# A change to a kernel

A Trainium2 kernel in Tile. Each change is traced through the code before it is run; then its result is given, and at the end why.

## The inputs

From the reference program:

~~~python
D_MODEL = 1024
BATCH = 1
SEQ = 1024
DEPTH = 1
N_META = 16
BLOCK = 128
WINDOW = 128
N_PAD = BLOCK - N_META
ROPE_THETA = 10000.0
SWA_HEADS = 8
SWA_KV_HEADS = 2
SWA_HEAD_DIM = 64
MLA_HEADS = 4
MLA_Q_RANK = 256
MLA_KV_RANK = 256
MLA_NOPE_DIM = 128
MLA_ROPE_DIM = 64
MLA_V_DIM = 128
SWA_Q_COLS = SWA_HEADS * SWA_HEAD_DIM
SWA_KV_COLS = SWA_KV_HEADS * SWA_HEAD_DIM
MLA_OUT_COLS = MLA_HEADS * MLA_V_DIM
D_MIX = SWA_Q_COLS + MLA_OUT_COLS
IN_SPLITS = (SWA_Q_COLS, SWA_Q_COLS + SWA_KV_COLS, SWA_Q_COLS + 2 * SWA_KV_COLS,
             SWA_Q_COLS + 2 * SWA_KV_COLS + MLA_Q_RANK,
             SWA_Q_COLS + 2 * SWA_KV_COLS + MLA_Q_RANK + MLA_KV_RANK)
IN_COLS = SWA_Q_COLS + 2 * SWA_KV_COLS + MLA_Q_RANK + MLA_KV_RANK + MLA_ROPE_DIM
N_GROUPS = 4
EXPERTS_PER_GROUP = 8
N_EXPERTS = N_GROUPS * EXPERTS_PER_GROUP
TOP_K = 2
D_EXPERT = 256
LN_EPS = 1e-5
RMS_EPS = 1e-6
ALPHA = (2.0 * DEPTH) ** 0.25
BETA = (8.0 * DEPTH) ** -0.25
NEG = -1e30
~~~

The reference program's inputs, by name, type and shape:

~~~text
x: float32 [1, 1024, 1024]
meta_tokens: float32 [16, 1024]
ln_in_g: float32 [1024]
ln_in_b: float32 [1024]
w_in: float32 [1, 1024, 1344]
swa_sinks: float32 [1, 8]
mla_q_norm_g: float32 [1, 256]
mla_w_uq: float32 [1, 256, 768]
mla_kv_norm_g: float32 [1, 256]
mla_w_ukv: float32 [1, 256, 1024]
swa_out_norm_g: float32 [1, 512]
mla_out_norm_g: float32 [1, 512]
w_o: float32 [1, 1024, 1024]
ln1_g: float32 [1, 1024]
ln1_b: float32 [1, 1024]
moe_w_group: float32 [1, 1024, 4]
moe_b_group: float32 [1, 4]
moe_w_router: float32 [1, 1024, 32]
moe_b_router: float32 [1, 32]
moe_w_gate: float32 [1, 32, 1024, 256]
moe_w_up: float32 [1, 32, 1024, 256]
moe_w_down: float32 [1, 32, 256, 1024]
ln2_g: float32 [1, 1024]
ln2_b: float32 [1, 1024]
~~~

## The kernel

This version passes the check below. Parts that the changes do not touch are left out, as marked.

~~~python
import math
from contextlib import ExitStack
import concourse.bass as bass
import concourse.tile as tile
from concourse import mybir
from concourse._compat import with_exitstack
F32 = mybir.dt.float32
F32R = mybir.dt.float32r
BF16 = mybir.dt.bfloat16
I32 = mybir.dt.int32
AF = mybir.ActivationFunctionType
OP = mybir.AluOpType
AX = mybir.AxisListType
PSUM = bass.MemoryType.PSUM
DRAM = bass.MemoryType.DRAM
D = 1024
NB = 8
NMETA = 16
NE = 32
ALPHA = 2.0 ** 0.25
LN_EPS = 1e-5
RMS_EPS = 1e-6
NEG = -1e30
MLA_SCALE = 192.0 ** -0.5
SWA_SCALE = 0.125
OOB = 1.0e6
C_ID, C_TRI, C_IOTA, C_E32 = 0, 128, 256, 384
C_TOK, C_D4, C_D8, C_WROW = 416, 424, 428, 436
C_END = 437
@with_exitstack
def layer_kernel(ctx, tc, x, meta, cst, rope, lnrows, gcol, small, wr_in, w_in, w_c, w_uq, w_ukv, w_o, w_e, c_bd, c_key, c_mask, out):
    nc = tc.nc
    V, S, G, PE = nc.vector, nc.scalar, nc.gpsimd, nc.tensor
    LD = nc.sync
    def pool(name, side=None, space=None):
        kw = dict(name=name, bufs=1, reuse_waits="tile")
        if side:
            kw["side"] = side
        if space is not None:
            kw["space"] = space
        return tc.tile_pool(**kw)
    keep = ctx.enter_context(pool("keep"))
    dram = ctx.enter_context(tc.tile_pool(name="dram", bufs=1, space=DRAM))
    sm = ctx.enter_context(pool("sm"))
    ctx.enter_context(tc.manual_schedule())
    h_d = dram.tile([NB, 128, D], F32, name="h_d")
    ht_d = dram.tile([NB + 1, 2, 128, 1024], F32, name="ht_d")
    o_d = dram.tile([NB, 128, 2, 1024], F32, name="o_d")
    h1_d = dram.tile([NB * 128, D], F32, name="h1_d")
    y_d = dram.tile([2 * NB * 128, D], F32, name="y_d")
    def st(shape, dt=F32, name="s", bufs=2):
        return sm.tile(shape, dt, name=name, tag=name, bufs=bufs)
    def f32(ap):
        return ap.bitcast(F32)
    def flat(t):
        return t.rearrange("p a b -> p (a b)")
    def copy_v(dst, src):
        V.tensor_copy(dst, src)
    def copy_s(dst, src):
        S.activation(dst, src, AF.Copy)
    def split(hi, lo, src):
        S.activation(hi, src, AF.Copy)
        V.tensor_tensor(lo, src, f32(hi), op=OP.subtract)
    def mm3(ps, a, b, first, last):
        PE.matmul(ps, a[0], b[0], start=first, stop=False)
        PE.matmul(ps, a[1], b[0], start=False, stop=False)
        PE.matmul(ps, a[0], b[1], start=False, stop=last)
    def rsqrt(v, k, E=None):
        E = E or G
# ... lines 70 to 82 left out
    def ln_stats(src, s6, q):
        V.bn_stats(s6[:, q, :], src[:, q * 512:(q + 1) * 512])
    def ln_coef(s6, E=None):
        E = E or G
        mv = st([128, 2], name="mv")
        V.bn_aggr(mv, flat(s6))
        v = st([128, 1], name="lnv")
        E.tensor_scalar(v, mv[:, 1:2], LN_EPS, None, op0=OP.add)
        r = rsqrt(v, 1, E)
        nm = st([128, 1], name="lnm")
        E.tensor_tensor(nm, mv[:, 0:1], r, op=OP.mult)
        E.tensor_scalar(nm, nm, -1.0, None, op0=OP.mult)
        return r, nm
    def ln_apply(dst, src, g, b, r, nm, eng=None):
        for q in range(2):
            c = slice(q * 512, (q + 1) * 512)
            S.activation(dst[:, c], src[:, c], AF.Identity, bias=nm[:, 0:1], scale=r[:, 0:1])
            V.tensor_tensor(dst[:, c], dst[:, c], g[:, c], op=OP.mult)
            (eng or V).tensor_tensor(dst[:, c], dst[:, c], b[:, c], op=OP.add)
    def bc_row(i):
        return bass.AP(tensor=lnrows.tensor, offset=lnrows.offset + i * D, ap=[[0, 128], [1, D]])
    def half_norm(pl, po, rd, nh, hd):
        o = pl.tile([128, nh, hd], F32, name="oh", tag="oh", bufs=1)
        V.tensor_tensor(o, po, rd[:, :, None].to_broadcast([128, nh, hd]), op=OP.mult)
        of = flat(o)
        sq = pl.tile([128, 512], F32, name="osq", tag="cn", bufs=2)
        ss = st([128, 1], name="oss")
        S.activation(sq, of, AF.Square, accum_out=ss)
        ms = st([128, 1], name="oms")
        G.tensor_scalar(ms, ss, 1.0 / 512, RMS_EPS, op0=OP.mult, op1=OP.add)
        return of, rsqrt(ms, 1)
    def half_out(pl, ps, ofr, dst, ntr):
        of, r = ofr
        S.activation(of, of, AF.Copy, scale=r[:, 0:1])
        p = ps.tile([128, 4, 128], F32, name="tr", tag="tr", bufs=ntr)
        for j in range(4):
            PE.transpose(p[:, j, :], of[:, j * 128:(j + 1) * 128], ident)
        oT = pl.tile([128, 4, 2, 128], F32R, name="oT", tag="oT", bufs=1)
        split(oT[:, :, 0, :], oT[:, :, 1, :], p)
        LD.dma_start(dst, f32(oT).rearrange("p a b c -> p (a b c)"))
    def rope_apply(dst, tmp, src, tab, hn, add):
        V.tensor_tensor(dst, src, tab[:, 0, None, :].to_broadcast([128, hn, 64]), op=OP.mult)
        V.tensor_tensor(tmp[:, :, 0:32], src[:, :, 32:64], tab[:, 1, None, 0:32].to_broadcast([128, hn, 32]), op=OP.mult)
        V.tensor_tensor(tmp[:, :, 32:64], src[:, :, 0:32], tab[:, 1, None, 32:64].to_broadcast([128, hn, 32]), op=OP.mult)
        add.tensor_tensor(dst, dst, tmp, op=OP.add)
    a1 = ExitStack()
    wcx = ExitStack()
    pwc = wcx.enter_context(pool("wc", side="right"))
    wch = pwc.tile([128, 8, 512], F32R, name="wch")
    wcl = pwc.tile([128, 8, 512], F32R, name="wcl")
    pw = a1.enter_context(pool("a1w", side="right"))
    pa = a1.enter_context(pool("a1"))
    ps = a1.enter_context(pool("a1p", space=PSUM))
    X = {}
    def load_x(n):
        X[n] = pa.tile([128, D], F32, name="x", tag="x", bufs=3)
        if n < 0:
            V.memset(X[n], 0.0)
            LD.dma_start(X[n][112:128, :], meta)
        else:
            LD.dma_start(X[n], x[n * 128:(n + 1) * 128, :])
    lng = pa.tile([128, D], F32, name="lng")
    lnb = pa.tile([128, D], F32, name="lnb")
# ... lines 146 to 149 left out
    cs = keep.tile([128, C_END], F32, name="cs")
    LD.dma_start(cs, cst)
    ident = cs[:, C_ID:C_ID + 128]
    smalls = keep.tile([128, 8 + 36], F32, name="smalls")
    gc = keep.tile([128, 12], F32, name="gc")
    rp = pa.tile([128, 9, 2, 64], F32, name="rp")
# ... lines 156 to 158 left out
    msk = pa.tile([128, 512], F32, name="msk")
    S.dma_start(msk, c_mask)
    identr = keep.tile([128, 128], F32R, name="identr")
    nsink = keep.tile([128, 8], F32, name="nsink")
    identb = keep.tile([128, 128], BF16, name="identb")
    maskb = keep.tile([128, 128], BF16, name="maskb")
    trib = keep.tile([128, 128], BF16, name="trib")
    onesb = keep.tile([128, 128], BF16, name="onesb")
    gs = keep.tile([128, 2], F32, name="gs")
    krT = keep.tile([128, 2, NMETA + NB * 128], F32R, name="krT")
    cm = keep.tile([128, 2, 2, NMETA], F32R, name="cm")
    def prep_consts():
        V.tensor_copy(identr, ident)
        V.tensor_scalar(nsink, smalls[:, 0:8], -1.0, None, op0=OP.mult)
        V.tensor_copy(identb, ident)
        V.tensor_copy(maskb, msk[:, 128:256])
        V.tensor_copy(trib, cs[:, C_TRI:C_TRI + 128])
        V.memset(onesb, 1.0)
        V.tensor_scalar(gs, gc[:, 0:2], MLA_SCALE, None, op0=OP.mult)
    wh = pw.tile([128, 8, 832], F32R, name="wh")
    wl = pw.tile([128, 8, 832], F32R, name="wl")
    H, HT, U, R, kts, vas, KS, QT, PT1, SM, OH = ({} for _ in range(11))
    banks = [(0, 448), (448, 832)]
    def new_kt(n):
        kts[n] = pa.tile([128, 2, 2, 256], F32R, name="kt", tag="kt", bufs=2)
    def ln_in(n):
        s6 = st([128, 2, 6], name="s6")
        ln_stats(X[n], s6, 0)
        ln_stats(X[n], s6, 1)
        R[n, "ln"] = ln_coef(s6)
    def ln_out(n):
        H[n] = pa.tile([128, D], F32, name="h", tag="h", bufs=2)
        r, nm = R.pop((n, "ln"))
        ln_apply(H[n], X.pop(n), lng, lnb, r, nm)
        if n >= 0:
            LD.dma_start(h_d[n], H[n])
    def h_tr(n):
        h = H.pop(n)
        HT[n] = []
        for q in range(2):
            p = ps.tile([128, 4, 128], F32, name="tr", tag="tr", bufs=3)
            for j in range(4):
                kt = 4 * q + j
                PE.transpose(p[:, j, :], h[:, kt * 128:(kt + 1) * 128], ident)
            ht = pa.tile([128, 2, 4, 128], F32R, name="ht", tag="ht", bufs=4)
            split(ht[:, 0], ht[:, 1], p)
            LD.dma_start(ht_d[n + 1, q], f32(ht).rearrange("p a b c -> p (a b c)"))
            HT[n].append(ht)
    def inproj(n, b, kt0, kt1):
        c0, c1 = banks[b]
        if (n, b) not in U:
            tag = f"u{b}" if n >= 0 else "sc"
            U[n, b] = ps.tile([128, 512], F32, name=tag, tag=tag, bufs=1 if n >= 0 else 2)
        for kt in range(kt0, kt1):
            ht = HT[n][kt // 4]
            mm3(U[n, b][:, 0:c1 - c0], (ht[:, 0, kt % 4, :], ht[:, 1, kt % 4, :]),
                (wh[:, kt, c0:c1], wl[:, kt, c0:c1]), kt == 0, kt == 7)
    def rope_part(n, b):
        if n not in R:
            R[n] = (pa.tile([128, 11, 64], F32, name="r", tag="r", bufs=1),
                    pa.tile([128, 11, 64], F32, name="rt", tag="rt", bufs=1))
        r, t = R[n]
        h0, hn = ((0, 7), (7, 4))[b]
        tab = rp[:, n if n >= 0 else NB]
        src = U[n, b][:, 0:hn * 64].rearrange("p (h d) -> p h d", d=64)
        rope_apply(r[:, h0:h0 + hn, :], t[:, h0:h0 + hn, :], src, tab, hn, G)
        if b == 1:
            vas[n] = pa.tile([128, 128], F32, name="va", tag="va", bufs=3)
            copy_s(vas[n], U[n, 1][:, 256:384])
    def stage_k(n):
        r, _ = R[n]
        ks = pa.tile([128, 3, 2, 2, 64], F32R, name="ks", tag="ks", bufs=1)
        rk = r[:, 8:11, :]
        for d in range(2):
            copy_v(ks[:, :, 0, d, :], rk)
        V.tensor_tensor(ks[:, :, 1, 0, :], rk, f32(ks[:, :, 0, 0, :]), op=OP.subtract)
        V.tensor_tensor(ks[:, :, 1, 1, :], rk, f32(ks[:, :, 0, 0, :]), op=OP.subtract)
        KS[n] = ks
    def tr_k(n):
        ks = KS.pop(n)
        pk = ps.tile([128, 4, 128], F32R, name="tr", tag="tr", bufs=3)
# ... lines 240 to 242 left out
        pr = ps.tile([128, 2, 128], F32R, name="tr", tag="tr", bufs=3)
# ... lines 244 to 258 left out
    def stage_q(n):
        r, _ = R.pop(n)
        qs = pa.tile([128, 8, 2, 64], F32R, name="qs", tag="qs", bufs=1)
        copy_v(qs[:, :, 0, :], r[:, 0:8, :])
        V.tensor_tensor(qs[:, :, 1, :], r[:, 0:8, :], f32(qs[:, :, 0, :]), op=OP.subtract)
        QT[n] = (qs, pa.tile([128, 8, 128], F32R, name="qT", tag="qT", bufs=1))
    def tr_q(n):
        qs, qT = QT[n]
        for q in range(2):
            pq = ps.tile([128, 4, 128], F32R, name="tr", tag="tr", bufs=3)
            for j in range(4):
                PE.transpose(pq[:, j, :], qs[:, 4 * q + j, :, :].rearrange("p a b -> p (a b)"), identr)
            copy_s(qT[:, 4 * q:4 * q + 4, :], f32(pq))
    def swa_scores(n, g):
# ... lines 273 to 277 left out
        pt = pa.tile([128, 4, 256], F32, name="pt", tag="pt", bufs=2)
        PT1[n, g] = pt
        scs = []
        for j2 in range(2):
            sc = ps.tile([128, 2, 256], F32, name="sc", tag="sc", bufs=2)
# ... lines 283 to 298 left out
    def swa_pt(n, g):
# ... lines 300 to 305 left out
        for kb in range(2):
            pp = ps.tile([128, 4, 128], F32, name="tr", tag="tr", bufs=3)
            for j in range(4):
                PE.transpose(pp[:, j, :], pt[:, j, kb * 128:(kb + 1) * 128], ident)
            pT = pa.tile([128, 4, 128], F32, name="pT", tag="pT", bufs=3)
            (copy_s if kb else copy_v)(pT, pp)
            PT1[n, g, "T"].append(pT)
    def swa_pv(n, g):
        if g == 0:
            U[n, "o"] = ps.tile([128, 8, 64], F32, name="po", tag="po", bufs=1)
        po = U[n, "o"]
        pTs = PT1.pop((n, g, "T"))
        for kb in range(2):
            vv = vas[n - 1 + kb]
            for j in range(4):
                PE.matmul(po[:, 4 * g + j, :], pTs[kb][:, j, :], vv[:, g * 64:(g + 1) * 64],
                          start=(kb == 0 and g == 0 and j == 0), stop=(kb == 1), skip_group_check=True)
    def swa_norm(n):
        vas.pop(n - 1)
        OH[n] = half_norm(pa, U.pop((n, "o")), SM[n][4], 8, 64)
    def swa_out(n):
        half_out(pa, ps, OH.pop(n), o_d[n, :, 0, :], 3)
    def wc_load(k):
        raw = pa.tile([128, 1024], F32, name="x", tag="x", bufs=3)
        LD.dma_start(raw, w_c[:, k * 1024:(k + 1) * 1024])
        R["wc", k] = raw
    def wc_split(k):
        split(flat(wch[:, 2 * k:2 * k + 2, :]), flat(wcl[:, 2 * k:2 * k + 2, :]), R.pop(("wc", k)))
    ln_in(0)
    ln_out(0)
    for kt in range(8):
        raw = pa.tile([128, 1024], F32, name="x", tag="x", bufs=3)[:, 0:832]
# ... lines 338 to 350 left out
    zz = pa.tile([128, 112], F32, name="zz")
# ... lines 352 to 415 left out
    pb = a2.enter_context(pool("a2"))
    ps = a2.enter_context(pool("a2p", space=PSUM))
    pc = ExitStack()
    pcp = pc.enter_context(pool("a2c", side="right"))
    uqh = pcp.tile([128, 2, 768], F32R, name="uqh")
    uql = pcp.tile([128, 2, 768], F32R, name="uql")
    ukh = pcp.tile([128, 2, 1024], F32R, name="ukh")
    ukl = pcp.tile([128, 2, 1024], F32R, name="ukl")
    rp2 = pb.tile([128, 8, 2, 64], F32, name="rp2")
    bd = pb.tile([64, 512], F32, name="bd", tag="cn", bufs=2)
    knT = pb.tile([128, 2, 4, NMETA + NB * 128], F32R, name="knT")
    vb = pb.tile([128, NB, 512], F32, name="vb")
    vm = pb.tile([64, 512], F32, name="vm")
    KW = NMETA + NB * 128
    CU, CN, CT = {}, {}, {}
    HT.clear()
    def ht_load(n):
        HT[n] = []
        for q in range(2):
            t = pcp.tile([128, 2, 4, 128], F32R, name="ht2", tag="ht2", bufs=2)
            G.dma_start(t.rearrange("p a b c -> p (a b c)"), ht_d[n + 1, q])
            HT[n].append(t)
    def c_proj(n, q):
        if q == 0:
            CU[n] = ps.tile([128, 512], F32, name="sc", tag="sc", bufs=5)
        c0 = 0 if n >= 0 else 256
        ht = HT[n][q]
        for k in range(4):
            kt = 4 * q + k
            mm3(CU[n][:, c0:512], (ht[:, 0, k, :], ht[:, 1, k, :]), (wch[:, kt, c0:512], wcl[:, kt, c0:512]), kt == 0, kt == 7)
    def cnorm(n):
        cn = pb.tile([128, 512], F32, name="cn", tag="cn", bufs=2)
        u = CU[n]
        j0 = 0 if n >= 0 else 1
        ss = st([128, 2], name="css")
        for j in range(j0, 2):
            S.activation(cn[:, j * 256:(j + 1) * 256], u[:, j * 256:(j + 1) * 256], AF.Square, accum_out=ss[:, j:j + 1])
        if n < 0:
            V.memset(ss[:, 0:1], 1.0)
        ms = st([128, 2], name="cms")
        G.tensor_scalar(ms, ss, 1.0 / 256, RMS_EPS, op0=OP.mult, op1=OP.add)
        CN[n] = cn, rsqrt(ms, 2)
    def cscale(n):
        cn, rr = CN[n]
        u = CU.pop(n)
        for j in range(0 if n >= 0 else 1, 2):
            S.activation(cn[:, j * 256:(j + 1) * 256], u[:, j * 256:(j + 1) * 256], AF.Copy, scale=rr[:, j:j + 1])
    def tr_c(n):
        cn, _ = CN.pop(n)
        j0 = 0 if n >= 0 else 1
        pc = ps.tile([128, 4, 128], F32, name="tr", tag="tr", bufs=2)
        for j in range(2 * j0, 4):
            PE.transpose(pc[:, j, :], cn[:, j * 128:(j + 1) * 128], ident)
        if n >= 0:
            s, j = divmod(n, 2)
            if j == 0:
                CT[s] = pcp.tile([128, 2, 4, 2, 128], F32R, name="ct", tag="ct", bufs=1)
# ... lines 473 to 475 left out
    def kv_nope(s, h0):
        c = CT[s]
        for hd in (h0, h0 + 1):
            p = ps.tile([128, 2, 128], F32, name="sc", tag="sc", bufs=5)
            for kt in range(2):
                mm3(p, (ukh[:, kt, hd * 128:(hd + 1) * 128], ukl[:, kt, hd * 128:(hd + 1) * 128]),
                    (c[:, :, 2 + kt, 0, :], c[:, :, 2 + kt, 1, :]), kt == 0, kt == 1)
            o0 = NMETA + s * 256
            split(knT[:, 0, hd, o0:o0 + 256], knT[:, 1, hd, o0:o0 + 256], flat(p))
    def kv_v(s):
        c = CT[s]
        for j in range(2):
            p = ps.tile([128, 512], F32, name="sc", tag="sc", bufs=5)
            for kt in range(2):
                mm3(p, (c[:, j, 2 + kt, 0, :], c[:, j, 2 + kt, 1, :]),
                    (ukh[:, kt, 512:1024], ukl[:, kt, 512:1024]), kt == 0, kt == 1)
            (copy_v if j else copy_s)(vb[:, 2 * s + j, :], p)
    def kv_meta():
        p = ps.tile([128, 4, NMETA], F32, name="sc", tag="sc", bufs=5)
# ... lines 495 to 499 left out
        cm4 = pb.tile([128, 2, 2, 4, NMETA], F32R, name="cm4")
        for j in range(4):
            copy_v(cm4[:, :, :, j, :], f32(cm))
        p = ps.tile([128, 512], F32, name="sc", tag="sc", bufs=5)
# ... lines 504 to 507 left out
    def q_rope(s):
        c = CT[s]
        qr[s] = pb.tile([128, 2, 4, 128], F32R, name="qr", tag="qr", bufs=2)
        QS[s] = []
        for j in range(2):
            n = 2 * s + j
            p = ps.tile([128, 4, 64], F32, name="sc", tag="sc", bufs=5)
            for kt in range(2):
                mm3(flat(p), (c[:, j, kt, 0, :], c[:, j, kt, 1, :]), (uqh[:, kt, 512:768], uql[:, kt, 512:768]), kt == 0, kt == 1)
            r = pb.tile([128, 4, 64], F32, name="r2", tag="r2", bufs=1)
            t = pb.tile([128, 4, 64], F32, name="t2", tag="t2", bufs=1)
            rope_apply(r, t, p, rp2[:, n], 4, G)
            qs = pb.tile([128, 4, 2, 64], F32R, name="qs2", tag="qs2", bufs=2)
# ... lines 521 to 523 left out
    def q_rope_tr(s):
        for j in range(2):
            pq = ps.tile([128, 4, 128], F32R, name="tr", tag="tr", bufs=2)
            for hd in range(4):
                PE.transpose(pq[:, hd, :], QS[s][j][:, hd, :, :].rearrange("p a b -> p (a b)"), identr)
            copy_s(qr[s][:, j, :, :], f32(pq))
    def q_nope(s, h0):
        c = CT[s]
        if h0 == 0:
            qn[s] = pb.tile([128, 2, 4, 256], F32R, name="qn", tag="qn", bufs=2)
        for hd in (h0, h0 + 1):
            p = ps.tile([128, 2, 128], F32, name="sc", tag="sc", bufs=5)
            for kt in range(2):
                mm3(p, (uqh[:, kt, hd * 128:(hd + 1) * 128], uql[:, kt, hd * 128:(hd + 1) * 128]),
                    (c[:, :, kt, 0, :], c[:, :, kt, 1, :]), kt == 0, kt == 1)
            split(qn[s][:, 0, hd, :], qn[s][:, 1, hd, :], flat(p))
# ... lines 540 to 542 left out
    for src, c0, c1 in ((w_ukv, 0, 1024), (w_ukv, 1024, 2048), (w_uq, 0, 768), (w_uq, 768, 1536)):
        raw = pb.tile([128, KW], F32, name="pt2", tag="pt2", bufs=4)
# ... lines 545 to 557 left out
    for i, (hi, lo, w, g) in enumerate(((ukh[:, 0, :], ukl[:, 0, :], 1024, gc[:, 2:3]), (ukh[:, 1, :], ukl[:, 1, :], 1024, gc[:, 3:4]),
                                        (uqh[:, 0, :], uql[:, 0, :], 768, gs[:, 0:1]), (uqh[:, 1, :], uql[:, 1, :], 768, gs[:, 1:2]))):
        r = raws[i][:, 0:w]
        V.tensor_scalar(r, r, g, None, op0=OP.mult)
# ... lines 562 to 577 left out
    def prep(s):
        a, b = 2 * s, 2 * s + 1
        return [
            lambda: (ht_load(a), c_proj(a, 0)),
            lambda: (c_proj(a, 1), cnorm(a), ht_load(b)),
            lambda: (cscale(a), c_proj(b, 0)),
            lambda: (c_proj(b, 1), cnorm(b), tr_c(a)),
            lambda: (cscale(b), tr_c(b)),
            lambda: (kv_nope(s, 0), q_rope(s)),
            lambda: (kv_nope(s, 2), q_nope(s, 0)),
            lambda: (q_nope(s, 2), kv_v(s), q_rope_tr(s)),
        ]
    def geom(n):
        W = NMETA + 128 * (n + 1)
        nch = -(-W // 512)
        cw = (-(-W // nch) + 15) // 16 * 16
        return [(c, min(W, c + cw)) for c in range(0, W, cw)]
    BL = {}
    def m_scores(n, hd):
        s, j = divmod(n, 2)
        chunks = geom(n)
        if hd == 0:
            BL[n] = dict(den=st([128, 4, 3], name="den2"), pm=pb.tile([128, 4, NMETA], F32, name="pm", tag="pm", bufs=2))
        b = BL[n]
        ch = []
        for ci, (c0, c1) in enumerate(chunks):
            sc = ps.tile([128, 512], F32, name="sc", tag="sc", bufs=5)
# ... lines 605 to 624 left out
        pt = pb.tile([128, KW], F32, name="pt2", tag="pt2", bufs=4)
# ... lines 626 to 630 left out
    def m_pt(n, hd):
# ... lines 632 to 634 left out
        for i0 in range(0, n + 1, 4):
            m = min(4, n + 1 - i0)
            pp = ps.tile([128, 4, 128], F32, name="tr", tag="tr", bufs=2)
# ... lines 638 to 640 left out
            pT = pb.tile([128, 4, 128], F32, name="pT2", tag="pT2", bufs=2)
            (copy_s if (hd + i0 // 4) % 2 else copy_v)(pT[:, 0:m, :], pp[:, 0:m, :])
            b["T", hd].append(pT)
    def m_pv(n, hd):
        b = BL[n]
        if hd == 0:
            b["po"] = ps.tile([128, 4, 128], F32, name="po", tag="po", bufs=1)
# ... lines 648 to 651 left out
        if hd == 3:
# ... lines 653 to 656 left out
            pmt = ps.tile([64, 128], F32, name="tr", tag="tr", bufs=2)
            PE.transpose(pmt, flat(b["pm"]), ident)
            pms = pb.tile([64, 128], F32, name="pms", tag="pms", bufs=2)
            copy_v(pms, pmt)
            b["pms"] = pms
    def m_meta(n):
        b = BL[n]
        PE.matmul(flat(b["po"]), b["pms"], vm, start=False, stop=True, skip_group_check=True)
        b["of"] = half_norm(pb, b["po"], b["rd"], 4, 128)
    def m_out(n):
        half_out(pb, ps, BL.pop(n)["of"], o_d[n, :, 1, :], 2)
    units = [(n, hd) for n in range(NB) for hd in range(4)]
    nu = len(units)
    LAG = 2
# ... lines 671 to 675 left out
    def open_wo():
        pc.close()
        wcx.close()
        wo["st"] = ExitStack()
        pwo = wo["st"].enter_context(pool("a3w", side="right"))
        wo["h"] = pwo.tile([128, 8, 1024], F32R, name="woh")
        wo["l"] = pwo.tile([128, 8, 1024], F32R, name="wol")
    def wo_part(k):
        raw = pb.tile([128, KW], F32, name="pt2", tag="pt2", bufs=4)[:, 0:1024]
        LD.dma_start(raw, w_o[:, k * 1024:(k + 1) * 1024])
        wo["r", k] = raw
    def wo_split(k):
        raw = wo.pop(("r", k))
        V.tensor_scalar(raw, raw, gc[:, 4 + k:5 + k], None, op0=OP.mult)
        split(wo["h"][:, k, :], wo["l"][:, k, :], raw)
# ... lines 691 to 716 left out
    idxX = keepB.tile([128, NE + 1], I32, name="idxX")
    idxY = keepB.tile([128, NE + 1], I32, name="idxY")
    asl = keepB.tile([128, NE + 1], F32, name="asl")
    wsl = keepB.tile([128, NE + 1], F32, name="wsl")
    pos_a = keepB.tile([128, NB, 2], F32, name="pos_a")
    key_a = keepB.tile([128, NB, 2], F32, name="key_a")
    val_a = keepB.tile([128, NB, 2, 3], F32, name="val_a")
    aacc = keepB.tile([128, NE], BF16, name="aacc")
    cand = keepB.tile([128, 7, NE], F32, name="cand")
    prevk = keepB.tile([128, 1], F32, name="prevk")
    widx = keepB.tile([128, 3], I32, name="widx")
    nov = keepB.tile([128, 1], I32, name="nov")
    Xb = [keepB.tile([128, D], F32, name=f"Xb{i}") for i in range(3)]
    rawp = ctx.enter_context(pool("rawp"))
    RAW = {}
    w_rows = w_e.rearrange("r (c f) -> (r c) f", c=3)
    nload = [0]
    def load_chunk(e, c):
        raw = rawp.tile([128, 2048], F32, name="rw", tag="rw", bufs=8)
        if e < NE:
            LD.dma_start(raw, w_e[e * 128:(e + 1) * 128, c * 2048:(c + 1) * 2048])
        else:
            G.indirect_dma_start(out=raw, out_offset=None, in_=w_rows,
                                 in_offset=bass.IndirectOffsetOnAxis(ap=widx[:, c:c + 1], axis=0),
                                 bounds_check=NE * 128 * 3 - 1, oob_is_err=False)
        RAW[e, c] = raw
    def load_next():
        e, c = divmod(nload[0], 3)
        if e <= NE:
            load_chunk(e, c)
            nload[0] += 1
    iota = cs[:, C_IOTA:C_IOTA + 128]
    def mod_pow2(dst, src, m, k):
        a = st([128, k], I32, name=f"mod{k}")
        V.tensor_copy(a, src)
        V.tensor_scalar(a, a, m - 1, None, op0=OP.bitwise_and)
        V.tensor_copy(dst, a)
    def finish_table(T, ix, iy, iw, ia):
        f = pb.tile([128, 2, T.shape[1]], F32, name="ft", tag="ft", bufs=1)
        for q in range(2):
            V.tensor_scalar(f[:, q, :], T[:, :, q], 0.0, OOB, op0=OP.is_equal, op1=OP.mult)
            V.scalar_tensor_tensor((ix, iy)[q], T[:, :, q], -1.0, f[:, q, :], op0=OP.add, op1=OP.add)
        V.tensor_copy(iw, T[:, :, 2])
        V.tensor_scalar(ia, T[:, :, 1], float(NB * 128), ALPHA, op0=OP.is_le, op1=OP.mult)
    a3 = ExitStack()
    pb = a3.enter_context(pool("a3"))
    ps = a3.enter_context(pool("a3p", space=PSUM))
    woh, wol = wo["h"], wo["l"]
    lng = pb.tile([128, D], F32, name="lng1")
    lnb = pb.tile([128, D], F32, name="lnb1")
    wr = pb.tile([128, 8, 36], F32, name="wr")
    T = ps.tile([128, NE, 3], F32, name="T", tag="T", bufs=1)
    OT, HR, MX, H1, LG, RT = ({} for _ in range(6))
    def o_load(n):
        OT[n] = []
        for a in range(2):
            t = pb.tile([128, 4, 2, 128], F32R, name="oT3", tag="oT3", bufs=4)
            G.dma_start(t.rearrange("p b c d -> p (b c d)"), o_d[n, :, a, :])
            OT[n].append(t)
        HR[n] = pb.tile([128, D], F32, name="hr", tag="hr", bufs=3)
        LD.dma_start(HR[n], h_d[n])
    def o_proj(n, q):
        if q == 0:
            MX[n] = ps.tile([128, 2, 512], F32, name="mix", tag="mix", bufs=2)
            RT[n, "s6"] = st([128, 2, 6], name="s6")
        mix, oT, hr = MX[n], OT[n], HR[n]
        c = slice(q * 512, (q + 1) * 512)
        for kt in range(8):
            a = oT[kt // 4][:, kt % 4]
            mm3(mix[:, q, :], (a[:, 0, :], a[:, 1, :]), (woh[:, kt, c], wol[:, kt, c]), kt == 0, kt == 7)
        V.scalar_tensor_tensor(hr[:, c], hr[:, c], ALPHA, mix[:, q, :], op0=OP.mult, op1=OP.add)
        ln_stats(hr, RT[n, "s6"], q)
    def ln_mid(n):
        H1[n] = HR.pop(n)
        r, nm = ln_coef(RT.pop((n, "s6")), V if n == NB - 1 else G)
        ln_apply(H1[n], H1[n], lng, lnb, r, nm)
        LD.dma_start(h1_d[n * 128:(n + 1) * 128, :], H1[n])
        if n + 2 < NB:
            o_load(n + 2)
    def h1_tr(n):
        h1 = H1.pop(n)
        for q in range(2):
            p = ps.tile([128, 4, 128], F32, name="tr", tag="tr", bufs=2)
            for j in range(4):
                kt = 4 * q + j
                PE.transpose(p[:, j, :], h1[:, kt * 128:(kt + 1) * 128], ident)
            hT = pb.tile([128, 4, 128], F32, name="h1T", tag="h1T", bufs=2)
            copy_s(hT, p)
            RT[n, q] = hT
    def logits(n):
        lg = ps.tile([128, 36], F32, name="rt", tag="rt", bufs=1)
        for kt in range(8):
            PE.matmul(lg, RT[n, kt // 4][:, kt % 4, :], wr[:, kt, :], start=(kt == 0), stop=(kt == 7))
        LG[n] = pb.tile([128, 36], F32, name="lg", tag="lg", bufs=5)
        V.tensor_copy(LG[n], lg)
    def route(n0, n1):
        nb = n1 - n0
        L = pb.tile([128, 4, 36], F32, name="L", tag="L", bufs=1)[:, 0:nb]
        for n in range(n0, n1):
            V.tensor_tensor(L[:, n - n0, :], LG.pop(n), smalls[:, 8:44], op=OP.add)
        cnt_ = [0]
        def T_(*shape, dt=F32):
            cnt_[0] += 1
            return pb.tile([128, 4] + list(shape), dt, name=f"rt_{cnt_[0]}", tag=f"rt_{cnt_[0]}", bufs=1)[:, 0:nb]
        def bc(a, k):
            return a[:, :, None].to_broadcast([128, nb, k])
        def first_hot(vals, mxv, width, dcol):
            e = T_(width)
            V.tensor_tensor(e, vals, bc(mxv, width), op=OP.is_equal)
            V.tensor_tensor(e, e, cs[:, None, dcol:dcol + width].to_broadcast([128, nb, width]), op=OP.mult)
            m = T_()
            V.tensor_reduce(m, e, axis=AX.X, op=OP.max)
            V.tensor_tensor(e, e, bc(m, width), op=OP.is_equal)
            return e
# ... lines 831 to 834 left out
        V.tensor_reduce(em, eg, axis=AX.X, op=OP.max)
        V.tensor_reduce(sg, eg, axis=AX.X, op=OP.add)
# ... lines 837 to 841 left out
        V.tensor_reduce(sel, sel4, axis=AX.X, op=OP.add)
# ... lines 843 to 847 left out
        A = T_(2, NE)
        for b in range(nb):
            for k, ok in ((0, o1), (1, o2)):
                V.tensor_tensor(A[:, b, k, :].rearrange("p (g e) -> p g e", g=4),
                                og[:, b, :, None].to_broadcast([128, 4, 8]),
                                ok[:, b, None, :].to_broadcast([128, 4, 8]), op=OP.mult)
        Ab = T_(NE, dt=BF16)
        V.tensor_tensor(Ab, A[:, :, 0, :], A[:, :, 1, :], op=OP.add)
        pp = ps.tile([128, nb, NE], F32, name="rt", tag="rt", bufs=1)
        for b in range(nb):
            PE.matmul(pp[:, b, :], trib, Ab[:, b, :], start=(b == 0), stop=False, skip_group_check=True)
            for b2 in range(b):
                PE.matmul(pp[:, b, :], onesb, Ab[:, b2, :], start=False, stop=False, skip_group_check=True)
            if n0:
                PE.matmul(pp[:, b, :], onesb, aacc, start=False, stop=(b == nb - 1), skip_group_check=True)
        ew, dn, prod = T_(2), T_(), T_(2, 2, NE)
        V.tensor_tensor(ew, m12, bc(m12[:, :, 0], 2), op=OP.subtract)
        S.activation(ew, ew, AF.Exp)
        for b in range(nb):
            V.tensor_tensor(prod[:, b, 1], A[:, b], cs[:, None, C_E32:C_E32 + NE].to_broadcast([128, 2, NE]), op=OP.mult)
        for b in range(nb):
            if n0 or b:
                V.tensor_tensor(aacc, aacc, Ab[:, b, :], op=OP.add)
            else:
                V.tensor_copy(aacc, Ab[:, 0, :])
        V.tensor_reduce(dn, ew, axis=AX.X, op=OP.add)
        V.tensor_tensor(dn, dn, sg, op=OP.mult)
        V.reciprocal(dn, dn)
        vals = val_a[:, n0:n1]
        V.tensor_tensor(vals[:, :, :, 2], ew, bc(dn, 2), op=OP.mult)
        tok = cs[:, C_TOK + n0:C_TOK + n1]
        V.tensor_copy(vals[:, :, 0, 0], tok)
        V.tensor_copy(vals[:, :, 1, 0], tok)
        V.tensor_copy(vals[:, :, 0, 1], tok)
        V.tensor_scalar(vals[:, :, 1, 1], tok, float(NB * 128), None, op0=OP.add)
        for b in range(nb):
            V.tensor_tensor(prod[:, b, 0], A[:, b], pp[:, b, None, :].to_broadcast([128, 2, NE]), op=OP.mult)
        pe2 = T_(2, 2)
        V.tensor_reduce(pe2.rearrange("p a b c -> p (a b) c"), prod.rearrange("p a b c d -> p (a b) c d"), axis=AX.X, op=OP.add)
        pos, eid = pe2[:, :, 0, :], pe2[:, :, 1, :]
        pmod = pos_a[:, n0:n1, :]
        pi = T_(2, dt=I32)
        V.tensor_copy(pi, pos)
        V.tensor_scalar(pi, pi, 127, None, op0=OP.bitwise_and)
        V.tensor_copy(pmod, pi)
        jj = T_(2)
        V.tensor_tensor(jj, pos, pmod, op=OP.subtract)
        V.scalar_tensor_tensor(key_a[:, n0:n1, :], jj, 0.25, eid, op0=OP.mult, op1=OP.add)
        V.tensor_scalar(jj, jj, 0.0, None, op0=OP.is_equal)
        vm2 = T_(2, 3)
        V.tensor_tensor(vm2.rearrange("p a b c -> p (a b) c"), vals.rearrange("p a b c -> p (a b) c"),
                        flat(jj)[:, :, None].to_broadcast([128, 2 * nb, 3]), op=OP.mult)
        for b in range(nb):
            for k in range(2):
                n = n0 + b
                O = pb.tile([128, 128], F32, name="O", tag="O", bufs=4)
                V.tensor_scalar(O, iota, pmod[:, b, k:k + 1], None, op0=OP.is_equal)
                Vk = pb.tile([128, NE, 3], F32, name="Vk", tag="Vk", bufs=4)
                V.tensor_tensor(Vk, A[:, b, k, :, None].to_broadcast([128, NE, 3]),
                                vm2[:, b, k, None, :].to_broadcast([128, NE, 3]), op=OP.mult)
                PE.matmul(flat(T), O, flat(Vk), start=(n == 0 and k == 0), stop=(n == NB - 1 and k == 1))
    LD.dma_start(lng, bc_row(2))
    LD.dma_start(lnb, bc_row(3))
# ... lines 911 to 915 left out
    for n in range(NB):
        o_proj(n, 0)
        if n >= 1:
            h1_tr(n - 1)
        o_proj(n, 1)
        if n >= 1:
            logits(n - 1)
        ln_mid(n)
        if n == 5:
            route(0, 4)
        if n == 7:
            route(4, 7)
        load_next()
    h1_tr(NB - 1)
    logits(NB - 1)
    route(NB - 1, NB)
    finish_table(T, idxX[:, 0:NE], idxY[:, 0:NE], wsl[:, 0:NE], asl[:, 0:NE])
    pcn = ps.tile([128, NE], F32, name="rt", tag="rt", bufs=1)
    PE.matmul(pcn, onesb, aacc, start=True, stop=True)
    cnt = keepB.tile([128, NE], F32, name="cnt")
    V.tensor_copy(cnt, pcn)
    a3.close()
    wo["st"].close()
    b1 = ExitStack()
    pw = b1.enter_context(pool("bw", side="right"))
    pb = b1.enter_context(pool("b"))
    ps = b1.enter_context(pool("bp", space=PSUM))
    WS, XS, ZS, GU, HD = ({} for _ in range(5))
    def ix(t):
        return slice(min(t, NE), min(t, NE) + 1)
    def gather_x(t):
        XS[t] = Xb[t % 3]
        G.indirect_dma_start(out=XS[t], out_offset=None, in_=h1_d,
                             in_offset=bass.IndirectOffsetOnAxis(ap=idxX[:, ix(t)], axis=0),
                             bounds_check=NB * 128 - 1, oob_is_err=False)
    def x_tr(t, q):
        X = XS[t]
        p = ps.tile([128, 4, 128], F32, name="tr", tag="tr", bufs=2)
        for j in range(4):
            kt = 4 * q + j
            PE.transpose(p[:, j, :], X[:, kt * 128:(kt + 1) * 128], ident)
        xh = pb.tile([128, 4, 128], F32R, name="xh", tag="xh", bufs=3)
        xl = pb.tile([128, 4, 128], F32R, name="xl", tag="xl", bufs=3)
        split(xh, xl, p)
        XS[t, q] = (xh, xl)
    def w_split(t, c):
        hi = pw.tile([128, 1024], F32R, name="wh", tag="wh", bufs=9)
        lo = pw.tile([128, 1024], F32R, name="wl", tag="wl", bufs=9)
        split(hi, lo, RAW[t, c // 2][:, (c % 2) * 1024:(c % 2 + 1) * 1024])
        WS[t, c] = (hi, lo)
    def gate_up(t, c):
        if c == 0:
            GU[t] = ps.tile([128, 512], F32, name="gu", tag="gu", bufs=2)
        hi, lo = WS.pop((t, c))
        for kt in (2 * c, 2 * c + 1):
            f = slice((kt % 2) * 512, (kt % 2 + 1) * 512)
            xh, xl = XS[t, kt // 4]
            mm3(GU[t], (xh[:, kt % 4, :], xl[:, kt % 4, :]), (hi[:, f], lo[:, f]), kt == 0, kt == 7)
    def hidden(t):
        gu = GU.pop(t)
        sil = pb.tile([128, 256], F32, name="sil", tag="sil", bufs=2)
        S.activation(sil, gu[:, 0:256], AF.Silu)
        hid = pb.tile([128, 256], F32, name="hid", tag="hid", bufs=2)
        V.scalar_tensor_tensor(hid, gu[:, 256:512], wsl[:, ix(t)], sil, op0=OP.mult, op1=OP.mult)
        HD[t] = hid
    def hid_tr(t):
        hid = HD[t]
        p = ps.tile([128, 2, 128], F32, name="tr", tag="tr", bufs=2)
        for f in range(2):
            PE.transpose(p[:, f, :], hid[:, f * 128:(f + 1) * 128], ident)
        hh = pb.tile([128, 2, 128], F32R, name="hh", tag="hh", bufs=2)
        hl = pb.tile([128, 2, 128], F32R, name="hl", tag="hl", bufs=2)
        split(hh, hl, p)
        HD[t] = (hh, hl)
    def down(t, q):
        hh, hl = HD[t]
        y = ps.tile([128, 512], F32, name="y", tag="y", bufs=4)
        for f in range(2):
            hi, lo = WS[t, 4 + f]
            c = slice(q * 512, (q + 1) * 512)
            mm3(y, (hh[:, f, :], hl[:, f, :]), (hi[:, c], lo[:, c]), f == 0, f == 1)
        if q == 0:
            ZS[t] = pb.tile([128, D], F32, name="Z", tag="Z", bufs=2)
        c = slice(q * 512, (q + 1) * 512)
        V.scalar_tensor_tensor(ZS[t][:, c], XS[t][:, c], asl[:, ix(t)], y, op0=OP.mult, op1=OP.add)
    def scatter(t):
        G.indirect_dma_start(out=y_d, out_offset=bass.IndirectOffsetOnAxis(ap=idxY[:, ix(t)], axis=0),
                             in_=ZS.pop(t), in_offset=None, bounds_check=2 * NB * 128 - 1, oob_is_err=False)
    def overflow_table():
        f = pb.tile([128, 7, NE], F32, name="ovf", tag="ovf", bufs=1)
        V.tensor_scalar(f, cand, prevk, 2 * OOB, op0=OP.is_le, op1=OP.mult)
        V.tensor_tensor(f, f, cand, op=OP.add)
        V.tensor_reduce(prevk, f, axis=AX.XY, op=OP.min)
# ... lines 1009 to 1013 left out
        V.scalar_tensor_tensor(wf, e, 384.0, b, op0=OP.mult, op1=OP.add)
        for c in range(3):
            V.tensor_scalar(widx[:, c:c + 1], wf, cs[:, C_WROW:C_WROW + 1], float(c), op0=OP.add, op1=OP.add)
        m = pb.tile([128, NB, 2], F32, name="ovm", tag="ovm", bufs=1)
        V.tensor_scalar(m, key_a, prevk, None, op0=OP.is_equal)
        vv = pb.tile([128, NB, 2, 3], F32, name="ovv", tag="ovv", bufs=1)
        V.tensor_tensor(vv.rearrange("p a b c -> p (a b) c"), val_a.rearrange("p a b c -> p (a b) c"),
                        flat(m)[:, :, None].to_broadcast([128, 2 * NB, 3]), op=OP.mult)
        T = ps.tile([128, 1, 3], F32, name="tr", tag="tr", bufs=2)
        for i in range(2 * NB):
            n, k = divmod(i, 2)
            O = pb.tile([128, 128], F32, name="Oo", tag="Oo", bufs=2)
# ... lines 1026 to 1028 left out
    def overflow_list():
        kt2 = pb.tile([128, 2, 7, NE], F32, name="kt2")
        LD.dma_start(kt2, c_key)
        ex = pb.tile([128, 7, NE], F32, name="ovf", tag="ovf", bufs=1)
        V.tensor_tensor(ex, cnt[:, None, :].to_broadcast([128, 7, NE]),
                        kt2[:, 1], op=OP.is_gt)
        nf = st([128, 1], name="nf", bufs=1)
        V.tensor_reduce(nf, ex, axis=AX.XY, op=OP.add)
        V.tensor_scalar(nov, nf, -1.0, 0.0, op0=OP.add, op1=OP.max)
        V.tensor_scalar(ex, ex, -OOB, OOB, op0=OP.mult, op1=OP.add)
        V.tensor_tensor(cand, ex, kt2[:, 0], op=OP.add)
        V.memset(prevk, -1.0)
    NT = NE + 1
    gather_x(0)
    gather_x(1)
    for c in range(6):
        w_split(0, c)
        if c % 2:
            load_next()
    x_tr(0, 0)
    x_tr(0, 1)
    for t in range(NT + 1):
        p = t - 1
        if t < NT:
            gate_up(t, 0)
        if p >= 0:
# ... lines 1055 to 1067 left out
        if t + 1 < NT:
            w_split(t + 1, 2)
            x_tr(t + 1, 0)
        if p >= 0:
# ... lines 1072 to 1075 left out
        if t + 1 < NT:
            w_split(t + 1, 3)
            load_next()
            x_tr(t + 1, 1)
            w_split(t + 1, 4)
            w_split(t + 1, 5)
            load_next()
        if t + 2 < NT:
            gather_x(t + 2)
        if t == 12:
# ... lines 1086 to 1108 left out
    with ExitStack() as c1:
        pb = c1.enter_context(pool("f"))
        lng = pb.tile([128, D], F32, name="lng2")
        lnb = pb.tile([128, D], F32, name="lnb2")
# ... lines 1113 to 1115 left out
        for n in range(NB):
            z = pb.tile([128, 2, D], F32, name="z", tag="z", bufs=8)
# ... lines 1118 to 1120 left out
        for n in range(NB):
            o = pb.tile([128, D], F32, name="o", tag="o", bufs=4)
# ... lines 1123 to 1153 left out
    pos = np.zeros((128, 9), np.float32)
# ... lines 1155 to 1162 left out
def kernel(**inputs):
# ... lines 1164 to 1166 left out
    A = {k: np.asarray(v) for k, v in inputs.items()}
    def kmaj(w):
        r, c = w.shape
        return np.ascontiguousarray(w.reshape(r // 128, 128, c).transpose(1, 0, 2).reshape(128, -1))
# ... lines 1171 to 1197 left out
    for k, v in arrays.items():
        ap = nc.dram_tensor(f"in_{k}_dram", v.shape, mybir.dt.from_np(v.dtype), kind="ExternalInput").ap()
# ... lines 1200 to 1202 left out
    o = nc.dram_tensor("out_0_dram", (1024, 1024), F32, kind="ExternalOutput").ap()
# ... lines 1204 to 1208 left out
~~~

## The check

Each version is built for the chip and then run in the instruction-level simulator with its race detector on. The run must end, and the outputs must be finite and agree with the reference within bounds. A version can fail by a data race, a semaphore race, a deadlock, NaN or inf, wrong values, a read of memory that it has not written, or a refusal by the build. The simulator fills memory that was never written with NaN and refuses most reads of bytes that still belong to an earlier tile. Tile gives a tile its slot at its first write; tiles of one tag take their slots in the order in which the code first writes them, while other ready work may be reordered; a deadlock over slots is found when the kernel is built.

## Change 1, to the kernel above

~~~diff
--- before.py
+++ after.py
@@ -731,8 +731,15 @@
     RAW = {}
     w_rows = w_e.rearrange("r (c f) -> (r c) f", c=3)
     nload = [0]
+    ring = {}
+    RA, RB = 8, 5
     def load_chunk(e, c):
-        raw = rawp.tile([128, 2048], F32, name="rw", tag="rw", bufs=8)
+        i = nload[0] % (RA + RB)
+        if i < RA:
+            raw = rawp.tile([128, 2048], F32, name="rw", tag="rw", bufs=RA)
+        else:
+            raw = ring["b"].tile([128, 2048], F32, name="rv", tag="rv", bufs=RB)
+        nload[0] += 1
         if e < NE:
             LD.dma_start(raw, w_e[e * 128:(e + 1) * 128, c * 2048:(c + 1) * 2048])
         else:
@@ -742,9 +749,8 @@
         RAW[e, c] = raw
     def load_next():
         e, c = divmod(nload[0], 3)
-        if e <= NE:
+        if e <= NE and (nload[0] < RA or "b" in ring):
             load_chunk(e, c)
-            nload[0] += 1
     iota = cs[:, C_IOTA:C_IOTA + 128]
     def mod_pow2(dst, src, m, k):
         a = st([128, k], I32, name=f"mod{k}")
@@ -807,17 +813,19 @@
         lg = ps.tile([128, 36], F32, name="rt", tag="rt", bufs=1)
         for kt in range(8):
             PE.matmul(lg, RT[n, kt // 4][:, kt % 4, :], wr[:, kt, :], start=(kt == 0), stop=(kt == 7))
-        LG[n] = pb.tile([128, 36], F32, name="lg", tag="lg", bufs=5)
+        LG[n] = pb.tile([128, 36], F32, name="lg", tag="lg", bufs=4)
         V.tensor_copy(LG[n], lg)
     def route(n0, n1):
         nb = n1 - n0
-        L = pb.tile([128, 4, 36], F32, name="L", tag="L", bufs=1)[:, 0:nb]
+        RB_ = {}
+        RT["r", n0] = RB_
+        L = pb.tile([128, 3, 36], F32, name="L", tag="L", bufs=1)[:, 0:nb]
         for n in range(n0, n1):
             V.tensor_tensor(L[:, n - n0, :], LG.pop(n), smalls[:, 8:44], op=OP.add)
         cnt_ = [0]
         def T_(*shape, dt=F32):
             cnt_[0] += 1
-            return pb.tile([128, 4] + list(shape), dt, name=f"rt_{cnt_[0]}", tag=f"rt_{cnt_[0]}", bufs=1)[:, 0:nb]
+            return pb.tile([128, 3] + list(shape), dt, name=f"rt_{cnt_[0]}", tag=f"rt_{cnt_[0]}", bufs=1)[:, 0:nb]
         def bc(a, k):
             return a[:, :, None].to_broadcast([128, nb, k])
         def first_hot(vals, mxv, width, dcol):
@@ -853,23 +861,11 @@
                                 ok[:, b, None, :].to_broadcast([128, 4, 8]), op=OP.mult)
         Ab = T_(NE, dt=BF16)
         V.tensor_tensor(Ab, A[:, :, 0, :], A[:, :, 1, :], op=OP.add)
-        pp = ps.tile([128, nb, NE], F32, name="rt", tag="rt", bufs=1)
-        for b in range(nb):
-            PE.matmul(pp[:, b, :], trib, Ab[:, b, :], start=(b == 0), stop=False, skip_group_check=True)
-            for b2 in range(b):
-                PE.matmul(pp[:, b, :], onesb, Ab[:, b2, :], start=False, stop=False, skip_group_check=True)
-            if n0:
-                PE.matmul(pp[:, b, :], onesb, aacc, start=False, stop=(b == nb - 1), skip_group_check=True)
         ew, dn, prod = T_(2), T_(), T_(2, 2, NE)
         V.tensor_tensor(ew, m12, bc(m12[:, :, 0], 2), op=OP.subtract)
         S.activation(ew, ew, AF.Exp)
         for b in range(nb):
             V.tensor_tensor(prod[:, b, 1], A[:, b], cs[:, None, C_E32:C_E32 + NE].to_broadcast([128, 2, NE]), op=OP.mult)
-        for b in range(nb):
-            if n0 or b:
-                V.tensor_tensor(aacc, aacc, Ab[:, b, :], op=OP.add)
-            else:
-                V.tensor_copy(aacc, Ab[:, 0, :])
         V.tensor_reduce(dn, ew, axis=AX.X, op=OP.add)
         V.tensor_tensor(dn, dn, sg, op=OP.mult)
         V.reciprocal(dn, dn)
@@ -880,32 +876,52 @@
         V.tensor_copy(vals[:, :, 1, 0], tok)
         V.tensor_copy(vals[:, :, 0, 1], tok)
         V.tensor_scalar(vals[:, :, 1, 1], tok, float(NB * 128), None, op0=OP.add)
-        for b in range(nb):
-            V.tensor_tensor(prod[:, b, 0], A[:, b], pp[:, b, None, :].to_broadcast([128, 2, NE]), op=OP.mult)
-        pe2 = T_(2, 2)
-        V.tensor_reduce(pe2.rearrange("p a b c -> p (a b) c"), prod.rearrange("p a b c d -> p (a b) c d"), axis=AX.X, op=OP.add)
-        pos, eid = pe2[:, :, 0, :], pe2[:, :, 1, :]
-        pmod = pos_a[:, n0:n1, :]
-        pi = T_(2, dt=I32)
-        V.tensor_copy(pi, pos)
-        V.tensor_scalar(pi, pi, 127, None, op0=OP.bitwise_and)
-        V.tensor_copy(pmod, pi)
-        jj = T_(2)
-        V.tensor_tensor(jj, pos, pmod, op=OP.subtract)
-        V.scalar_tensor_tensor(key_a[:, n0:n1, :], jj, 0.25, eid, op0=OP.mult, op1=OP.add)
-        V.tensor_scalar(jj, jj, 0.0, None, op0=OP.is_equal)
-        vm2 = T_(2, 3)
-        V.tensor_tensor(vm2.rearrange("p a b c -> p (a b) c"), vals.rearrange("p a b c -> p (a b) c"),
-                        flat(jj)[:, :, None].to_broadcast([128, 2 * nb, 3]), op=OP.mult)
-        for b in range(nb):
-            for k in range(2):
-                n = n0 + b
-                O = pb.tile([128, 128], F32, name="O", tag="O", bufs=4)
-                V.tensor_scalar(O, iota, pmod[:, b, k:k + 1], None, op0=OP.is_equal)
-                Vk = pb.tile([128, NE, 3], F32, name="Vk", tag="Vk", bufs=4)
-                V.tensor_tensor(Vk, A[:, b, k, :, None].to_broadcast([128, NE, 3]),
-                                vm2[:, b, k, None, :].to_broadcast([128, NE, 3]), op=OP.mult)
+        def part_pp():
+            pp = ps.tile([128, nb, NE], F32, name="rt", tag="rt", bufs=1)
+            for b in range(nb):
+                PE.matmul(pp[:, b, :], trib, Ab[:, b, :], start=(b == 0), stop=False, skip_group_check=True)
+                for b2 in range(b):
+                    PE.matmul(pp[:, b, :], onesb, Ab[:, b2, :], start=False, stop=False, skip_group_check=True)
+                if n0:
+                    PE.matmul(pp[:, b, :], onesb, aacc, start=False, stop=(b == nb - 1), skip_group_check=True)
+            for b in range(nb):
+                if n0 or b:
+                    V.tensor_tensor(aacc, aacc, Ab[:, b, :], op=OP.add)
+                else:
+                    V.tensor_copy(aacc, Ab[:, 0, :])
+            RB_["pp"] = pp
+        def part_c():
+            pp = RB_["pp"]
+            for b in range(nb):
+                V.tensor_tensor(prod[:, b, 0], A[:, b], pp[:, b, None, :].to_broadcast([128, 2, NE]), op=OP.mult)
+            pe2 = T_(2, 2)
+            V.tensor_reduce(pe2.rearrange("p a b c -> p (a b) c"), prod.rearrange("p a b c d -> p (a b) c d"), axis=AX.X, op=OP.add)
+            pos, eid = pe2[:, :, 0, :], pe2[:, :, 1, :]
+            pmod = pos_a[:, n0:n1, :]
+            pi = T_(2, dt=I32)
+            V.tensor_copy(pi, pos)
+            V.tensor_scalar(pi, pi, 127, None, op0=OP.bitwise_and)
+            V.tensor_copy(pmod, pi)
+            jj = T_(2)
+            V.tensor_tensor(jj, pos, pmod, op=OP.subtract)
+            V.scalar_tensor_tensor(key_a[:, n0:n1, :], jj, 0.25, eid, op0=OP.mult, op1=OP.add)
+            V.tensor_scalar(jj, jj, 0.0, None, op0=OP.is_equal)
+            vm2 = T_(2, 3)
+            V.tensor_tensor(vm2.rearrange("p a b c -> p (a b) c"), vals.rearrange("p a b c -> p (a b) c"),
+                            flat(jj)[:, :, None].to_broadcast([128, 2 * nb, 3]), op=OP.mult)
+            RB_["O"] = []
+            for b in range(nb):
+                for k in range(2):
+                    O = pb.tile([128, 128], F32, name="O", tag="O", bufs=6)
+                    V.tensor_scalar(O, iota, pmod[:, b, k:k + 1], None, op0=OP.is_equal)
+                    Vk = pb.tile([128, NE, 3], F32, name="Vk", tag="Vk", bufs=6)
+                    V.tensor_tensor(Vk, A[:, b, k, :, None].to_broadcast([128, NE, 3]),
+                                    vm2[:, b, k, None, :].to_broadcast([128, NE, 3]), op=OP.mult)
+                    RB_["O"].append((n0 + b, k, O, Vk))
+        def part_t():
+            for n, k, O, Vk in RB_["O"]:
                 PE.matmul(flat(T), O, flat(Vk), start=(n == 0 and k == 0), stop=(n == NB - 1 and k == 1))
+        return part_pp, part_c, part_t
     LD.dma_start(lng, bc_row(2))
     LD.dma_start(lnb, bc_row(3))
     LD.dma_start(wr, wr_in)
@@ -915,20 +931,31 @@
         G.memset(xx, 0.0)
     for n in range(NB):
         o_proj(n, 0)
+        if n >= 2:
+            logits(n - 2)
+        if n == 5:
+            r1[1]()
+        if n == 4:
+            r1 = route(0, 3)
+        if n == 7:
+            r2 = route(3, 6)
+        o_proj(n, 1)
+        ln_mid(n)
         if n >= 1:
             h1_tr(n - 1)
-        o_proj(n, 1)
-        if n >= 1:
-            logits(n - 1)
-        ln_mid(n)
+        if n == 4:
+            r1[0]()
         if n == 5:
-            route(0, 4)
-        if n == 7:
-            route(4, 7)
+            r1[2]()
         load_next()
+    logits(NB - 2)
+    r2[0]()
+    r2[1]()
     h1_tr(NB - 1)
+    r2[2]()
     logits(NB - 1)
-    route(NB - 1, NB)
+    for f in route(NB - 2, NB):
+        f()
     finish_table(T, idxX[:, 0:NE], idxY[:, 0:NE], wsl[:, 0:NE], asl[:, 0:NE])
     pcn = ps.tile([128, NE], F32, name="rt", tag="rt", bufs=1)
     PE.matmul(pcn, onesb, aacc, start=True, stop=True)
@@ -938,6 +965,7 @@
     wo["st"].close()
     b1 = ExitStack()
     pw = b1.enter_context(pool("bw", side="right"))
+    ring["b"] = pw
     pb = b1.enter_context(pool("b"))
     ps = b1.enter_context(pool("bp", space=PSUM))
     WS, XS, ZS, GU, HD = ({} for _ in range(5))
@@ -960,8 +988,9 @@
         XS[t, q] = (xh, xl)
     def w_split(t, c):
         hi = pw.tile([128, 1024], F32R, name="wh", tag="wh", bufs=9)
-        lo = pw.tile([128, 1024], F32R, name="wl", tag="wl", bufs=9)
-        split(hi, lo, RAW[t, c // 2][:, (c % 2) * 1024:(c % 2 + 1) * 1024])
+        raw = RAW[t, c // 2][:, (c % 2) * 1024:(c % 2 + 1) * 1024]
+        lo = raw.bitcast(F32R)
+        split(hi, lo, raw)
         WS[t, c] = (hi, lo)
     def gate_up(t, c):
         if c == 0:
~~~

### Trace

1. The diff, in order.
   - `load_chunk`/`load_next`: chunk i goes to tag `rw` (8 slots) if i%13 < 8, else to `rv` (5 slots) in pool `bw`; the `nload` increment moves into `load_chunk`.
   - `lg` goes from 5 slots to 4; `L` and the `rt_*` tiles go from 4 blocks to 3.
   - `route` becomes a front half plus `part_pp` (PSUM tag `rt`), `part_c` (reads `pp`, fills `O`/`Vk`, 6 slots each) and `part_t` (matmuls into `T`).
   - The block loop moves `logits`, `h1_tr` and the route parts.
   - `ring["b"] = pw`; `w_split` drops tag `wl` and writes `lo` over the raw chunk through `bitcast(F32R)`.

2. Ring indices. In the block loop `load_next` runs 8 times, giving loads 0..7 (0..7 < 8, all `rw`). With `ring["b"]` set, the three calls before the expert loop make loads 8, 9, 10 in `rv`. `(e, c)` comes from `divmod` before the increment, so no chunk is skipped. Load k goes to the tag of load k-13: 13→0, 21→8. The last three that `load_next` makes, 96, 97, 98, give 96%13=5, 6, 7, in `rw`. `rv` is never asked for before its pool exists.

3. Does a longer raw lifetime block the loader? A raw chunk now lives until the matmuls that read `lo`. Two calls per trip are printed and a third appears to lie in left-out lines; on that count trip t makes loads 11+3t to 13+3t, which go to the tags of chunks 3t-2, 3t-1 and 3t. Chunk 3t-1 holds the down weights of expert t-1, chunk 3t the first gate weights of expert t. The calls of `down` and of the later `gate_up` are left out, so this closes only as far as the printed lines show; nothing printed contradicts it.

4. In-place `lo`. `S.activation(hi, src, AF.Copy)` reads raw; `V.tensor_tensor(lo, src, f32(hi), op=OP.subtract)` reads `hi`, so it follows the ScalarE read. Output and first input are the same addresses element by element, both fp32, which has only the 1× form for two tensors. All operands are SBUF. The two halves of a raw chunk are disjoint. The matmul operand is last written through a float32r view, although a plain F32 DMA filled the tile before. Whether the builder objects to that earlier writer is not shown by any line; it remains a small refusal risk.

5. Space. Expert phase: `wl` gave back 9·4 KiB = 36 KiB and `rv` takes 5·8 KiB = 40 KiB, a growth of 4 KiB. The printed tiles come to about 64 (`rw`) + 36 (`wh`) + 40 (`rv`) + 33 (pool `b`) + 12 (`keep`) + 14 (`Xb` and small tables), near 200 KiB, plus `sm`; left-out tiles prevent an exact total. Attention-output phase: `O` +1024 B, `Vk` +768 B, against `prod` −512, `A` −256, `lg` −144, `L` −144 and smaller `rt_*` savings: nearly level.

6. Names and trips of the routing. `logits(n-2)` runs at n=2..7 for blocks 0..5, then 6 and 7 after the loop. `route(0, 3)` at n=4 follows `logits(2)`; `route(3, 6)` at n=7 follows `logits(5)`; `route(6, 8)` follows `logits(7)`. `r1` is made at n=4 and first indexed at n=4 by `r1[0]()`, then at n=5. `nb` is 3, 3, 2, within the 3-block tiles. `h1T` has 2 slots: `h1_tr(n-1)` fills them at the end of trip n and `logits(n-1)` reads them in trip n+1 before the next fill. `lg`: three live at n=4, 4 slots suffice.

7. Values. `aacc` is copied by `r1[0]`, then read by r2's matmuls and updated after them. `T` starts at n=0, k=0 and stops at n=7, k=1, in a tag of its own with one slot, and the three `part_t` runs keep that order. `pp` starts only at b=0. Numbers agree with the old grouping.

8. `hr` has 3 slots. `ln_mid(n)` calls `o_load(n + 2)`, which takes the slot of block n-1; `h1_tr(n-1)`, its last reader, now stands after `ln_mid(n)`. At n=1 `HR[3]` needs the slot of `H1[0]`. Is that a cycle? The load sits on the sync queue; the transposes on PE need only `H1[0]`, the identity and a `tr` slot. The sync queue merely stalls until PE has passed. No cycle between engines arises from it.

9. PSUM tag `rt` has `bufs=1` and serves both `lg` and `pp`. In the old code `route` used up `pp` before the next `logits`. Now:
   - n=4, end: `r1[0]()` writes `pp` into the only slot.
   - n=5: `o_proj(5, 0)`, then `logits(3)`, whose first matmul writes a new `rt` tile and so needs `pp` released.
   - Still n=5, after it: `r1[1]()`, whose `V.tensor_tensor(prod[:, b, 0], A[:, b], pp[...])` is the last reader of `pp`.

   Who waits on whom? The PE matmul of `logits(3)` waits for the VectorE reads in `part_c`. On VectorE, `V.tensor_copy(LG[n], lg)` of `logits(3)` stands before `part_c` and waits for that matmul. The Trainium skill's PSUM page says the VectorE queue is strict FIFO, so in written order the reads of `pp` cannot pass the blocked copy: a closed circle.

10. Could reordering break it? `part_c` has no data dependence on `LG[3]`; a scheduler free to move ready work could place the `pp` reads ahead of the copy, and the slot would come free. Against that stands `ctx.enter_context(tc.manual_schedule())`, under which the whole kernel is traced and whose name points to keeping the written order. If the order is kept, the cycle is certain, with no chance of timing. The tail avoids the pattern: `logits(6)`, `r2[0]()`, `r2[1]()` finish `pp` before `logits(7)`.

11. Weighing. The ring, the in-place residue and the routing values hold on the printed lines. The `rt` slot at n=5 is the one place where a first write precedes, on the same engines, the reader that must free it; it would be met while slots are assigned, before any value is computed. The forecast is a deadlock, with the main doubt being how freely ready VectorE work is moved, and a lesser one the builder's view of the float32r bitcast.

Verdict before the run: it deadlocks (chance of passing: 30 in 100).

### Result

The version deadlocked.

~~~text
DeadlockException: Deadlock detected!
Tile rt_5765 (needed by I-5766, InstMatmult from kernel.py::815) is waiting for a slot of tag 'rt' (without tag= or offset=, a tile's tag is its name) of pool 'a3p' (bufs=1); all of that tag's slots are held by rt_5725.
If the tiles on a line above must be live at the same time, raise bufs= for their tag or give some of them another tag.
  line 1233, in kernel: with tile.TileContext(nc) as tc:
~~~

## Trying a fix

Step 9 found this: `rt_5765`, wanted by matmul `I-5766`, is the `lg` of `logits(3)`; `rt_5725`, the holder in `a3p`, is the `pp` of `r1[0]()`. The repair must put `r1[1]()` before `logits(3)`; raising `bufs` would cost PSUM. The tail already has that order.

~~~diff
--- before.py
+++ after.py
@@ -932,8 +932,8 @@
     for n in range(NB):
         o_proj(n, 0)
+        if n == 5:
+            r1[1]()
         if n >= 2:
             logits(n - 2)
-        if n == 5:
-            r1[1]()
         if n == 4:
             r1 = route(0, 3)
~~~

At n=5 `part_c` needs only `pp`, finished by earlier matmuls, so its VectorE reads end and `logits(3)` gets the slot. The six `O` and six `Vk` tiles fit their slots, and `r1[2]()` still follows. No tile is added. What remains is what the deadlock may have hidden: the expert ring with left-out callers, the SBUF total, and a float32r view over bytes that an F32 DMA filled. Chance of passing: 77 in 100.

The patched version was refused by the build.

~~~text
DOES NOT COMPILE: [INTERNAL_ERROR] [NCC_INLA001] Unhandled exception with message: === BIR verification failed ===
Reason: Instruction output is consumed by FP32r matmult I-6454 but is not rounded to FP32r
Instruction: I-5210
Opcode: DMACopy
Instruction Source: (DMACopy: I-5210)Source Kernel "kernel:"File "kernel.py",line 744
Output index: 0
Argument AP:
Access Pattern: [[2048,128],[1,2048]]
Offset: 0
Memory Location: {rw_5209}@SB<0,45184>(128x8192)#Internal DebugInfo: <rw_5209||[128, 2048]>
[cut]
~~~

### A second try, on top of the first

The deadlock is gone, and a refusal that it hid shows, at the risk named in steps 4 and 11. In the part printed before `[cut]`, `I-5210` is the DMACopy at line 744, `LD.dma_start(raw, w_e[...])`, filling `rw_5209` as plain F32. FP32r matmul `I-6454` consumes that memory. The line of the change that makes this possible is `lo = raw.bitcast(F32R)`: `mm3` then reads the chunk's own bytes as float32r. A repair must leave no float32r reader of a raw chunk, in `gate_up` and `down` alike. Restoring `wl` would add 36 KiB beside `rv`, and a rounding load would spoil the residue. So `lo` stays F32 in place, and its product alone becomes an fp32 matmul, with `xh` or `hh` viewed through `f32`.

~~~diff
--- before.py
+++ after.py
@@ -62,8 +62,8 @@
         S.activation(hi, src, AF.Copy)
         V.tensor_tensor(lo, src, f32(hi), op=OP.subtract)
-    def mm3(ps, a, b, first, last):
+    def mm3(ps, a, b, first, last, view=lambda ap: ap):
         PE.matmul(ps, a[0], b[0], start=first, stop=False)
         PE.matmul(ps, a[1], b[0], start=False, stop=False)
-        PE.matmul(ps, a[0], b[1], start=False, stop=last)
+        PE.matmul(ps, view(a[0]), b[1], start=False, stop=last)
     def rsqrt(v, k, E=None):
         E = E or G
@@ -990,5 +990,5 @@
         hi = pw.tile([128, 1024], F32R, name="wh", tag="wh", bufs=9)
         raw = RAW[t, c // 2][:, (c % 2) * 1024:(c % 2 + 1) * 1024]
-        lo = raw.bitcast(F32R)
+        lo = raw
         split(hi, lo, raw)
         WS[t, c] = (hi, lo)
@@ -1000,5 +1000,5 @@
             f = slice((kt % 2) * 512, (kt % 2 + 1) * 512)
             xh, xl = XS[t, kt // 4]
-            mm3(GU[t], (xh[:, kt % 4, :], xl[:, kt % 4, :]), (hi[:, f], lo[:, f]), kt == 0, kt == 7)
+            mm3(GU[t], (xh[:, kt % 4, :], xl[:, kt % 4, :]), (hi[:, f], lo[:, f]), kt == 0, kt == 7, f32)
     def hidden(t):
         gu = GU.pop(t)
@@ -1023,5 +1023,5 @@
             hi, lo = WS[t, 4 + f]
             c = slice(q * 512, (q + 1) * 512)
-            mm3(y, (hh[:, f, :], hl[:, f, :]), (hi[:, c], lo[:, c]), f == 0, f == 1)
+            mm3(y, (hh[:, f, :], hl[:, f, :]), (hi[:, c], lo[:, c]), f == 0, f == 1, f32)
         if q == 0:
             ZS[t] = pb.tile([128, D], F32, name="Z", tag="Z", bufs=2)
~~~

Both operands of the third product are now F32, and the two float32r products read only `hi`, `xh`, `xl`, `hh` and `hl`, which `split` writes. The residue keeps full fp32, so the values should not suffer. No tile or slot is added, and the ring of 13 stays. New is a PSUM group mixing fp32 and float32r matmuls, which no printed line tries; a fault at run time may also remain. Chance of passing: 82 in 100.

The patched version passed the check.

The run confirms that the build takes the mix of fp32 and float32r products and that the values hold; it was not run on a chip. The patch cures both faults and adds no needless order, giving up float32r for the `lo` product. The first forecast's "needs only `pp`" is false: `part_c` also reads `A`, `prod` and `vals`, written earlier by `route(0, 3)`. The first try's "must" is too strong: moving `r1[0]()` to stand after `logits(3)`, just ahead of `r1[1]()`, would also keep any new `rt` tile from being written between the write of `pp` and its last read.

## Why change 1 failed

Pool `a3p` gives tag `rt` `bufs=1`, and `lg` and `pp` share it: a new `rt` tile waits for the old one's last reader, so that reader must not be queued behind work that waits for the new tile. Before the change `route` read `pp` to the end before any later `logits`.

The build's verification gives the second rule: a raw chunk that a float32r matmul consumes has to be rounded to float32r by the DMA from `w_e` that fills it too, not only by its last writer. The tag `wl` kept it before, since `split` alone wrote that float32r tile.

On a chip. The build stops while the instructions are being ordered, so no program exists and nothing reaches a chip.

The trace in hindsight. Step 9 decided the first fault. Step 10's ground, that `manual_schedule()` "points to keeping the written order", was a guess from a name; the first result shows that the reads of `pp` were not moved ahead. Step 4 saw the second fault but rated it a "small refusal risk", and step 11's claim that the in-place residue holds is false: the build refused it. Step 5 is false in one number, "33 (pool `b`)": the printed tiles of that pool sum to 28 KiB for `xh` through `Z` plus 3968 bytes for `ovf`, `kt2`, `ovm`, `ovv` and `Oo`, about 31.9 KiB. Steps 3 and 8 rested in part on left-out lines; the patched version passed with their ring and `hr` slots unchanged, and with step 5's space.

To carry over. When a routine is split into parts and other calls are placed between them, list every tile that one part writes and a later part reads. For each tag, count the tiles that the calls in between first write: where they exceed the free slots, the reads that free a slot must not be queued behind work that waits for that slot. When a result is moved into another tile's bytes, check every writer of those bytes against what its readers demand of the dtype.
